# A change to a kernel

A Trainium2 kernel in raw Bass. Each change is traced through the code before it is run; then its result is given, and at the end why.

## The inputs

From the reference program:

~~~python
D_MODEL = 1024
BATCH = 1
SEQ = 256
DEPTH = 2
HEAD_DIM = 64
RWKV_DIM = 3 * D_MODEL // 8
CONV_DIM = D_MODEL // 4
ATTN_DIM = D_MODEL - RWKV_DIM - CONV_DIM
RWKV_HEADS = RWKV_DIM // HEAD_DIM
CONV_GROUPS = CONV_DIM // HEAD_DIM
ATTN_HEADS = ATTN_DIM // HEAD_DIM
DECAY_LORA = 32
ICLR_LORA = 32
VRES_LORA = 16
GATE_LORA = 64
RWKV_IN = 3 * RWKV_DIM + DECAY_LORA + ICLR_LORA + GATE_LORA
CONV_IN = 3 * CONV_DIM
ATTN_IN = 3 * ATTN_DIM
N_IN = RWKV_IN + CONV_IN + ATTN_IN
CONV_WIDTH = 3
DILATED_PATTERNS = ((128, 1), (512, 4), (2048, 16))
ATTN_BLOCK = 128
DIL_SPAN = ATTN_BLOCK * 16
ROPE_THETA = 10000.0
D_FF = 3584
N_EXPERTS = 8
TOP_K = 2
MOE_BLOCK = 128
N_DENSE = (DEPTH + 1) // 2
N_MOE = DEPTH // 2
NORM_EPS = 1e-6
GN_EPS = 64e-5
kernel_name = 'hybrid_rwkv7_shortconv_dilatedattn_moe'
~~~

The reference program's inputs, by name, type and shape:

~~~text
x: float32 [1, 256, 1024]
mix_norm: float32 [2, 1024]
w_in: float32 [2, 1024, 3200]
tshift_mu: float32 [2, 1280]
vres_w_in: float32 [1, 1024, 16]
vres_mu: float32 [1, 16]
vres_v0: float32 [1, 384]
vres_v2: float32 [1, 16, 384]
decay_w0: float32 [2, 384]
decay_w2: float32 [2, 32, 384]
iclr_a0: float32 [2, 384]
iclr_a2: float32 [2, 32, 384]
gate_g2: float32 [2, 64, 384]
k_k: float32 [2, 384]
k_a: float32 [2, 384]
r_k: float32 [2, 6, 64]
ln_x_w: float32 [2, 384]
ln_x_b: float32 [2, 384]
conv_w: float32 [2, 3, 256]
conv_out_norm: float32 [2, 4, 64]
q_norm: float32 [2, 64]
k_norm: float32 [2, 64]
attn_out_norm: float32 [2, 6, 64]
w_o: float32 [2, 1024, 1024]
ffn_norm: float32 [2, 1024]
dense_wg: float32 [1, 1024, 3584]
dense_wu: float32 [1, 1024, 3584]
dense_wd: float32 [1, 3584, 1024]
router: float32 [1, 1024, 8]
moe_wg: float32 [1, 8, 1024, 3584]
moe_wu: float32 [1, 8, 1024, 3584]
moe_wd: float32 [1, 8, 3584, 1024]
~~~

## The kernel

This version passes the check below. Parts that the changes do not touch are left out, as marked.

~~~python
from contextlib import ExitStack
import numpy as np
import concourse.bass as bass
from concourse import mybir
F32 = mybir.dt.float32
F32R = mybir.dt.float32r
I32 = mybir.dt.int32
U8 = mybir.dt.uint8
ALU = mybir.AluOpType
ACT = mybir.ActivationFunctionType
AX = mybir.AxisListType
P = 128
D = 1024
T = 256
L = 2
KT = D // P
# ... lines 17 to 23 left out
C = 64
# ... lines 25 to 32 left out
NORM_EPS = 1e-6
# ... lines 34 to 38 left out
for _name, _n in (("ident", P), ("ones", P), ("pair", P), ("rot", P), ("cos", T), ("sin", T), ("strict", C),
                  ("incl", C), ("eye", C), ("bias", 3 * P), ("iota", P), ("tri", P), ("selin", 6 * SEL_ROWS), ("selout", 6 * P)):
# ... lines 41 to 51 left out
def constant_tables():
# ... lines 53 to 57 left out
    put("ident", np.eye(P))
    put("ones", np.ones((P, P)))
# ... lines 60 to 79 left out
    bias = np.where(seen > 0, np.log(np.maximum(seen, 1)), -1e30)
    put("bias", np.concatenate([bias[:P, :P], bias[P:, :]], axis=1))
# ... lines 82 to 98 left out
def decoder_trunk(nc, x, consts, masks, params, lora, vres_v2, w_in, vres_w, w_o, dense_wg, dense_wu, dense_wd,
                  router, moe_wg, moe_wu, moe_wd, out):
    with ExitStack() as ctx:
        def sem(name):
            return ctx.enter_context(nc.semaphore(name))
        ring = ctx.enter_context(nc.sbuf_tensor("ring", [P, SLOTS, HALF], F32))
        ARENA = 26100
        arena = ctx.enter_context(nc.sbuf_tensor("arena", [P, ARENA], F32))
        mask8 = ctx.enter_context(nc.sbuf_tensor("mask8", [P, 12 * C], U8))
# ... lines 108 to 114 left out
        da_hi = ctx.enter_context(nc.sbuf_tensor("da_hi", [P, 4 * T], F32R))
        da_lo = ctx.enter_context(nc.sbuf_tensor("da_lo", [P, 4 * T], F32R))
        psum = ctx.enter_context(nc.psum_tensor("bank", [P, 8, 512], F32))
        bank = [psum[:, b, :] for b in range(8)]
        h_hi, h_lo = (a[:, :].rearrange("p (k t) -> p k t", k=KT) for a in (acts_hi, acts_lo))
        xg_hi, xg_lo = (a[:, 0:KT * P] for a in (acts_hi, acts_lo))
        at_hi, at_lo = (a[:, KT * P:KT * T].rearrange("p (b n) -> p b n", b=2) for a in (acts_hi, acts_lo))
        class Region:
            def __init__(self, ap, size):
                self.ap, self.size, self.at = ap, size, 0
            def take(self, n):
                a = self.at
                self.at += n
                assert self.at <= self.size, (self.at, self.size)
                return self.ap[:, a:a + n]
        keep = Region(arena[:, :], ARENA)
        cst = keep.take(N_CONST)
        prm = keep.take(L * N_PARAM)
        lora_w = keep.take(L * RW).rearrange("p (l n) -> p l n", l=L)
        v2w = keep.take(RW)
        vres_wt = keep.take(KT * 16).rearrange("p (k n) -> p k n", k=KT)
# ... lines 136 to 143 stand in the diff
        v_att = keep.take(2 * RW).rearrange("p (b n) -> p b n", b=2)
        v_first = keep.take(NRT * T).rearrange("p (i t) -> p i t", i=NRT)
        w65 = keep.take(NRT * NC * (C + 1)).rearrange("p (i c t) -> p i c t", i=NRT, c=NC)
        QUAD = 2 * NRT * C
        ALL = 2 * QUAD
        gram = [keep.take(ALL) for _ in range(4)]
        inv_w, a_gate, tmp1, tmp2 = [g.rearrange("p (i t) -> p i t", i=NRT) for g in gram]
        g_gate = keep.take(NRT * T).rearrange("p (i t) -> p i t", i=NRT)
        bonus = keep.take(NRT * T).rearrange("p (i t) -> p i t", i=NRT)
        tok_all = keep.take(4 * RW)
        lora_in = keep.take(T)
        pv = keep.take(T)
        state = arena[:, keep.at - 2 * T:keep.at - 2 * T + NRT * HD].rearrange("p (i v) -> p i v", i=NRT)
        head_rn = keep.take(T)
        sq_qk = keep.take(6 * T).rearrange("p (k t) -> p k t", k=6)
        o_tok = sq_qk.rearrange("p k t -> p (k t)")[:, 0:2 * RW].rearrange("p (b h d) -> p b h d", b=2, h=HEADS)
        o_sq = sq_qk.rearrange("p k t -> p (k t)")[:, 2 * RW:4 * RW].rearrange("p (b h d) -> p b h d", b=2, h=HEADS)
        probs = [keep.take(3 * P) for _ in range(2)]
        assert keep.at <= ARENA
        kk = tok_all[:, 0:2 * RW].rearrange("p (i t) -> p i t", i=NRT)
        sig_w = tok_all[:, 2 * RW:4 * RW].rearrange("p (i t) -> p i t", i=NRT)
        aT = hT[:, 0:3, :]
        bT = hT[:, 3:6, :]
# ... lines 167 to 182 left out
        x_tok = moe.take(2 * D).rearrange("p (b d) -> p b d", b=2)
        h_tok = moe.take(2 * D).rearrange("p (b d) -> p b d", b=2)
# ... lines 185 to 194 left out
        mask_in = sq_qk.rearrange("p k t -> p (k t)")[:, 0:12 * C]
        gated_all = gated.rearrange("p b e s -> p (b e s)")
        yg = gated_all[:, D:2 * D]
# ... lines 198 to 207 left out
        def spread(ap, n):
            return ap.rearrange("p (a m) -> p a m", a=1).to_broadcast([ap.shape[0], n, ap.shape[1]])
        def stretch(ap, n):
            return ap.rearrange("p (m a) -> p m a", a=1).to_broadcast([ap.shape[0], ap.shape[1], n])
# ... lines 212 to 221 left out
            return ap[e:e + HD, h // 2, c * C:(c + 1) * C]
        def by_six(ap):
            return ap.rearrange("p (a t) -> p a t", t=C)
        def half(ap, e):
            return ap[:, e * QUAD:(e + 1) * QUAD]
        ident = const("ident")
        ones = const("ones")
        selin = const("selin").rearrange("p (t m) -> p t m", t=6)
        selout = const("selout", SEL_ROWS).rearrange("p (t m) -> p t m", t=6)
        lmask = mask8[:, :].rearrange("p (a l m) -> p a l m", a=2, l=6)
        eye = const("eye")
        x_in = sem("x_in")
        ident_in = sem("ident_in")
        consts_in = sem("consts_in")
        inputs_in = sem("inputs_in")
        ring_in = [sem(f"ring_in{s}") for s in range(SLOTS)]
        hi_ready = sem("hi_ready")
        lo_ready = sem("lo_ready")
        pc_free = sem("pc_free")
        x_turned = sem("x_turned")
        x_kept = sem("x_kept")
# ... lines 243 to 248 stand in the diff
        unit_kept = sem("unit_kept")
        lora_ready = sem("lora_ready")
        vres_shifted = sem("vres_shifted")
        lora_act = sem("lora_act")
        lora_done = sem("lora_done")
        lora_kept = sem("lora_kept")
        cs_ready = sem("cs_ready")
        w_ready = sem("w_ready")
        hs_sq = sem("hs_sq")
        hs_sum = sem("hs_sum")
        hs_rec = sem("hs_rec")
        hs_root = sem("hs_root")
        hs_bc = sem("hs_bc")
        hs_used = sem("hs_used")
        qk_sq = sem("qk_sq")
        bonus_in = sem("bonus_in")
        bonus_sum = sem("bonus_sum")
        bonus_ready = sem("bonus_ready")
        rw_ready = sem("rw_ready")
        rot_done = sem("rot_done")
        rope_ready = sem("rope_ready")
# ... lines 270 to 353 left out
        dve_step = sem("dve_step")
# ... lines 355 to 393 left out
        slot_of, count_of, before = [], [], []
# ... lines 395 to 418 left out
        SUM_BANKS = (7, 5, 3, 5)
        WO_BANKS = (0, 1, 6, 7)
        TURN_AT = 2
        N_INPUTS = 5
# ... lines 423 to 481 left out
        def _(pool):
            pool_steps = [0]
            def then(ins):
                pool_steps[0] += 1
                ins.then_inc(pool_step, 1)
                pool.wait_ge(pool_step, pool_steps[0])
            def convolution(l):
# ... lines 489 to 494 left out
                for back in (1, 2):
                    for i in range(2):
                        then(pool.tensor_scalar(conv_tmp[:, back:T], cu[:, i, 0:T - back],
                                                param(l, "conv_w", 2 * (2 - back) + i), None, ALU.mult))
                        then(pool.tensor_tensor(cy[:, i, back:T], cy[:, i, back:T], conv_tmp[:, back:T], ALU.add))
# ... lines 500 to 510 left out
                                       ALU.mult).then_inc(raw_masked, 1)
                convolution(l)
                pool.wait_ge(tt_done, 10 * l + 10)
                pool.memset(y_cross[0:C, 0:RW], 0.0).then_inc(yc_zero, 1)
        @block.tensor
        def _(pe):
            def mm(out_, lhsT, rhs, start=True, stop=True):
                return pe.matmul(out_, lhsT, rhs, start=start, stop=stop)
            pe.wait_ge(x_in, 16)
            pe.wait_ge(ident_in, 16)
            for i in range(4):
                for k in range(2):
                    for b in range(2):
                        c0 = k * T + b * P
                        last = pe.transpose(bank[i][:, c0:c0 + P], x_tok[:, b, (2 * i + k) * P:(2 * i + k + 1) * P],
                                            ident)
                        if i == k == b == 0:
                            last.then_inc(pc_free, PIECES)
                last.then_inc(x_turned, 1)
            def three(out_, a_hi, a_lo, b_hi, b_lo, first, final, **kw):
                pe.matmul(out_, a_hi, b_hi, start=first, stop=False, **kw)
                pe.matmul(out_, a_hi, b_lo, start=False, stop=False, **kw)
# ... lines 533 to 544 stand in the diff
                    last = mm(bank[b][0:SEL_ROWS, 0:T], selin[:, t, :], sq, t == 0, t == len(tiles) - 1)
                last.then_inc(hs_sum, 1)
            def head_spread(n, n_tiles, banks):
                pe.wait_ge(hs_root, n + 1)
                for t in range(n_tiles):
                    last = mm(bank[banks[t // 2]][:, t % 2 * T:t % 2 * T + T], selout[:, t, :],
                              head_rn[0:SEL_ROWS, :])
                last.then_inc(hs_bc, 1)
            def project(l, place, kind, n, first, final, u):
                g = UNIT0[l] + u
                ch = CHUNKS[place]
                ns = [halves[("in", l, ch, hf)] for hf in range(2)]
                if first and ch in SPLIT_IN:
                    pe.wait_ge(lo_ready, IN0[l, ch] + 4)
                    pe.wait_ge(h_low, KT * (2 * l + 1))
                elif first:
                    for m in ns:
                        pe.wait_ge(ring_in[slot_of[m]], count_of[m])
                if g >= 4:
                    pe.wait_ge(unit_kept, g - 3)
                b = bank[g % 4]
                for k in range(KT):
# ... lines 567 to 573 left out
                    elif kind == "cm":
                        c0 = n % 4 * P
                        last = mm(b[:, 0:T], w[:, c0:c0 + P], hT[:, k, :], k == 0, k == KT - 1)
                    elif kind == "vres":
                        last = mm(b[0:16, 0:T], vres_wt[:, k, :], hT[:, k, :], k == 0, k == KT - 1)
                    else:
                        h = hT[:, k, n * P:(n + 1) * P]
                        if kind == "va":
                            last = mm(b[:, 0:T], h, w[:, 2 * P:4 * P], k == 0, k == KT - 1)
                        else:
                            last = mm(b[:, 0:P], h, w[:, 0:P], k == 0, k == KT - 1)
                last.then_inc(unit_done, 1)
            def lora_product(kind, l, banks):
                for i in range(NRT):
                    o = bank[banks[i // 2]][:, i % 2 * T:i % 2 * T + T]
                    cols = slice(i * P, (i + 1) * P)
                    if kind == "v":
                        last = mm(o, v2w[0:16, cols], pv[0:16, :])
                    else:
                        r0, r1 = {"w": (0, 32), "a": (32, 64), "g": (64, 128)}[kind]
                        last = mm(o, lora_w[r0:r1, l, cols], lora_in[r0:r1, :])
# ... lines 595 to 599 left out
            def out_product(l, j, tiles, first, final):
                for m in (2 * j, 2 * j + 1):
                    for k in tiles:
                        w = half_cols(slot_of[halves[("o", l, m // 4, k // 4)]])[:, k % 4, m % 4 * P:(m % 4 + 1) * P]
                        last = pe.matmul(bank[WO_BANKS[j]][:, m % 2 * T:(m % 2 + 1) * T], w, pT[:, y_tiles[k], :],
                                         start=first and m % 2 == 0 and k == tiles[0],
                                         stop=final and k == tiles[-1], skip_group_check=True)
                return last
            def token_major(src, u, b):
                for i in range(NRT):
                    last = pe.transpose(bank[b][:, i * P:(i + 1) * P], src[:, i, u * P:(u + 1) * P], ident)
                last.then_inc(tok_done, 1)
            def recurrence(l):
                kT, vT, rT = pT[:, 3:6, :], pT[:, 6:9, :], pT[:, 0:3, :]
                def gram_product(x1, x2, b0):
                    for u in range(2):
                        for i in range(NRT):
                            for c in (2 * u, 2 * u + 1):
                                for h in (2 * i, 2 * i + 1):
                                    q = c % 2 * C
                                    last = mm(bank[b0 + h % 2][q:q + C, (u * NRT + i) * C:(u * NRT + i + 1) * C],
                                              feature_block(x1, h, c), feature_block(x2, h, c))
                    last.then_inc(gram_done, 1)
                def chunk_products(e, b, lhs, rhs):
                    for u in range(2):
                        for i in range(NRT):
                            for c in (2 * u, 2 * u + 1):
                                h, q = 2 * i + e, c % 2 * C
                                last = mm(bank[b][q:q + C, (u * NRT + i) * C:(u * NRT + i + 1) * C],
                                          block_of(lhs, h, c), block_of(rhs, h, c))
                    return last
                def token_products(u, b, lhs, rhs):
                    for h in range(HEADS):
                        for c in (2 * u, 2 * u + 1):
                            q = c % 2 * C
                            last = mm(bank[b][q:q + C, h * HD:(h + 1) * HD], block_of(lhs, h, c),
# ... lines 636 to 686 left out
                for u in range(2):
                    for h in range(HEADS):
                        for q in range(2):
                            c, e = 2 * u + q, h % 2 * HD
                            at = (u * NRT + h // 2) * C
                            last = mm(bank[q][e:e + HD, at:at + C], token_block(tok_a, h, c), block_of(invT, h, c))
                last.then_inc(ta_done, 1)
                def state_terms(c, lhs, rhs, start, stop):
                    for h in range(HEADS):
                        e = h % 2 * HD
                        last = pe.matmul(bank[4][e:e + HD, h // 2 * HD:(h // 2 + 1) * HD], token_block(lhs, h, c),
                                         token_block(rhs, h, c), start=start and h < 2, stop=stop,
                                         skip_group_check=True)
                    return last
                def outputs(chunks):
                    for h in range(HEADS):
                        for c in chunks:
                            q = c % 2 * C
                            mm(bank[(5, 2)[c // 2]][q:q + C, h * HD:(h + 1) * HD], block_of(gram[3], h, c),
                               token_block(tok_v, h, c), True, False)
                        for c in chunks:
                            q = c % 2 * C
                            last = mm(bank[(5, 2)[c // 2]][q:q + C, h * HD:(h + 1) * HD], block_of(gram[2], h, c),
                                      token_block(u_tok, h, c), False, True)
                    return last
                def from_state(c):
                    q = c % 2 * C
                    for src, b, done in ((ta_t, 6, u_done), (rT, 0, yc_done)):
                        for h in range(HEADS):
                            i, e = h // 2, h % 2 * HD
                            last = mm(bank[b + h % 2][q:q + C, i * HD:(i + 1) * HD],
# ... lines 718 to 759 left out
                for j in range(4):
# ... lines 761 to 763 left out
                    if j == 1:
                        pe.wait_ge(yn_ready, l + 1)
                        for u in range(2):
                            for i in range(NRT):
                                at = i % 2 * T + u * P
                                last = pe.transpose(bank[4 + i // 2][:, at:at + P],
                                                    y_tok[:, u * RW + i * P:u * RW + (i + 1) * P], ident)
                        last.then_inc(yt_done, 1)
            def scores(l, h):
# ... lines 773 to 779 left out
                mm(bank[2][:, 0:P], qT[r, h // 2, 0:P], kT[r, h // 2, 0:P])
                mm(bank[2][:, P:3 * P], qT[r, h // 2, P:T], kT[r, h // 2, :]).then_inc(sc_done, 1)
            def turn_probs(l, h):
# ... lines 783 to 786 left out
                for b in range(3):
                    last = pe.transpose(bank[3][:, b * P:(b + 1) * P], probs[a % 2][:, b * P:(b + 1) * P], ident)
                last.then_inc(tp_done, 1)
            def times_v(l, h):
# ... lines 791 to 793 left out
                mm(bank[3][:, 384:448], probs_t[:, 0:P], v_att[:, 0, cols])
                mm(bank[3][:, 448:512], probs_t[:, P:2 * P], v_att[:, 0, cols], True, False)
                mm(bank[3][:, 448:512], probs_t[:, 2 * P:3 * P], v_att[:, 1, cols], False, True).then_inc(pv_done, 1)
            def turn_output(l):
                pe.wait_ge(on_ready, l + 1)
                for b in range(2):
                    for i in range(NRT):
                        last = pe.transpose(bank[6 + b][:, i * P:(i + 1) * P],
                                            o_tok[:, b, 2 * i:2 * i + 2, :].rearrange("p h d -> p (h d)"), ident)
                last.then_inc(ot_done, 1)
            for l in range(L):
# ... lines 805 to 808 left out
                for u, unit in enumerate(us):
# ... lines 810 to 816 left out
                    if at == ("cm", 8):
                        pe.wait_ge(hs_used, 3 * l + 1)
                        for i in range(6):
                            last = mm(bank[5 + i // 2][:, i % 2 * T:i % 2 * T + T], const("rot"), pT[:, 16 + i, :])
                        last.then_inc(rot_done, 1)
                    if at == ("cm", 0):
                        pe.wait_ge(rope_ready, l + 1)
                        pe.wait_ge(lora_act, l + 1)
                        pe.wait_ge(inputs_in, 16 * N_INPUTS)
# ... lines 826 to 830 left out
                        if l:
                            pe.wait_ge(lora_kept, LORA0[l] + 2)
                            pe.wait_ge(vres_shifted, l)
                            lora_product("v", l, (6, 7))
                    if at == ("cm", 7):
                        pe.wait_ge(lora_kept, LORA0[l] + LORAS[l])
                        pe.wait_ge(hs_sq, 2 * l + 1)
                        head_sum(3 * l + 1, [tmp1[:, i, :] for i in range(NRT)], 4)
                    if at == ("cm", 13):
                        head_spread(3 * l + 1, 3, (5, 6))
                    if at == ("cm", 14):
                        pe.wait_ge(bonus_in, l + 1)
                        for i in range(NRT):
                            last = mm(bank[(4, 7)[i // 2]][:, i % 2 * T:i % 2 * T + T], const("pair"), tmp2[:, i, :])
                        last.then_inc(bonus_sum, 1)
                recurrence(l)
                pe.wait_ge(y_out, l + 1)
                for j in range(4):
                    out_product(l, j, RWKV, False, True).then_inc(wo_done, 1)
                    if j:
                        sum_squares(2 * l + 1, 2 * j - 2)
# ... lines 852 to 857 stand in the diff
                            pe.wait_ge(ds_done if kind == "g" else da_ready, j)
                        for q in range(4):
                            pe.wait_ge(lo_ready, DENSE0 + 4 * place_of[(kind, j)] + q + 1)
                            for i in range(2):
                                k = 2 * q + i
                                if kind == "g" and j == 0:
                                    pe.wait_ge(h_low, KT + k + 1)
                                for t in range(4):
                                    ws = slice(i * CW + t * P, i * CW + (t + 1) * P)
                                    last_ = three_w(bank[(0 if kind == "g" else 2) + t // 2][:, t % 2 * T:t % 2 * T + T],
                                                    w_hi[:, q, ws], w_lo[:, q, ws], h_hi[:, k, :], h_lo[:, k, :],
                                                    k == 0 and t % 2 == 0, k == KT - 1)
                            last_.then_inc(pc_free, 1)
                    def down(j):
                        pe.wait_ge(da_low, j + 1)
                        for q in range(4):
                            pe.wait_ge(lo_ready, DENSE0 + 4 * place_of[("d", j)] + q + 1)
                            for dt in range(KT):
                                ws = slice(dt * P, (dt + 1) * P)
                                last_ = three_w(bank[4 + dt // 2][:, dt % 2 * T:dt % 2 * T + T],
                                                w_hi[:, q, ws], w_lo[:, q, ws],
# ... lines 879 to 882 left out
                    def three_w(*a):
                        return three(*a, skip_group_check=True)
# ... lines 885 to 890 left out
            for b in range(2):
                for k in range(KT):
                    if b == 0:
                        pe.wait_ge(h_ready, KT * (2 * L - 1) + k + 1)
                    last = mm(bank[0][:, b * NE:(b + 1) * NE], hT[:, k, b * P:(b + 1) * P], router_w[:, k, :],
                              k == 0, k == KT - 1)
            last.then_inc(logit_done, 1)
            for f in range(8):
                src, b, hf = (hT, xT)[f // 4], f // 2 % 2, f % 2
                if f >= 4:
                    pe.wait_ge(act_turned, f - 3)
                for i in range(4):
                    last = pe.transpose(bank[4 + f % 4][:, i * P:(i + 1) * P], src[:, 4 * hf + i, b * P:(b + 1) * P],
                                        ident)
                last.then_inc(pe_turned, 1)
            sel = small[:, 0:16]
            pe.wait_ge(route_sel, 1)
            mm(bank[1][:, 0:8], const("tri"), sel[:, 0:8])
            mm(bank[1][:, 8:16], const("tri"), sel[:, 8:16], True, False)
            mm(bank[1][:, 8:16], ones, sel[:, 0:8], False, True)
            mm(bank[1][:, 16:24], ones, sel[:, 0:8], True, False)
            mm(bank[1][:, 16:24], ones, sel[:, 8:16], False, True).then_inc(rank_done, 1)
            def moe_pass(p):
                def turn_combine():
                    pe.wait_ge(gated_ready, p + 1)
                    pe.wait_ge(act_turned, 8)
                    for f in range(4):
                        if f >= 2:
                            pe.wait_ge(cb_kept, 4 * p + f - 1)
                        for i in range(2):
                            for b in range(2):
                                c0 = i * T + b * P
                                last_ = pe.transpose(bank[6 + f % 2][:, c0:c0 + P], gated[:, b, 2 * f + i, :], ident)
                        last_.then_inc(cb_done, 1)
                def gather(e, at1):
                    for f in range(2):
                        for i in range(4):
                            k = 4 * f + i
                            for b in range(2):
                                last_ = mm(bank[1 + 2 * f][:, i * P:(i + 1) * P], h_tok[:, b, k * P:(k + 1) * P],
# ... lines 931 to 944 left out
                def turn(j, at1):
# ... lines 946 to 950 left out
                    for i in range(4):
                        last_ = pe.transpose(bank[6][:, i * P:(i + 1) * P], act_b[j % 2][:, i * P:(i + 1) * P],
                                             ident)
# ... lines 954 to 963 left out
                def scatter(at1):
                    pe.wait_ge(yg_kept, at1 * 2 + 2)
                    pe.wait_ge(cbe_ready, at1 + 1)
                    for f in range(4):
                        b, hf = f // 2, f % 2
                        mm(bank[(6, 7, 4, 5)[f]][:, :], combine_e[:, b * P:(b + 1) * P],
# ... lines 970 to 1004 left out
        def _(act):
            steps = [0]
            def then(ins):
                steps[0] += 1
                ins.then_inc(act_step, 1)
                act.wait_ge(act_step, steps[0])
            def copy(o, i, **kw):
                return act.activation(o, i, ACT.Copy, **kw)
            act.dma_start(mask_in, masks).then_inc(inputs_in, 16)
            act.dma_start(lora_w, lora.rearrange("l p n -> p l n")).then_inc(inputs_in, 16)
            act.dma_start(v2w[0:16, :], vres_v2).then_inc(inputs_in, 16)
            act.dma_start(vres_wt, vres_w.rearrange("(k p) n -> p k n", p=P)).then_inc(inputs_in, 16)
            act.dma_start(router_w, router.rearrange("(k p) n -> p k n", p=P)).then_inc(inputs_in, 16)
            for i in range(4):
                act.wait_ge(x_turned, i + 1)
                copy(xT[:, 2 * i:2 * i + 2, :].rearrange("p k t -> p (k t)"), bank[i][:, :]).then_inc(x_kept, 1)
            def high_h(n):
                for k in range(KT):
                    act.wait_ge(h_ready, KT * n + k + 1)
                    copy(h_hi[:, k, :], hT[:, k, :]).then_inc(h_high, 1)
            def split_in(l, ch):
                for q in range(4):
                    n = halves[("in", l, ch, q // 2)]
                    if q % 2 == 0:
                        act.wait_ge(ring_in[slot_of[n]], count_of[n])
                    copy(w_hi[:, q, :], ring[:, slot_of[n], q % 2 * PIECE:(q % 2 + 1) * PIECE]).then_inc(hi_ready, 1)
            def norm(n, ready, between=None):
                done, base, tiles = ready
                for i in range(KT // tiles):
                    act.wait_ge(done, base + i + 1)
                    ks = slice(tiles * i, tiles * (i + 1))
# ... lines 1036 to 1043 stand in the diff
            def keep_unit(l, u, kind, n):
                g = UNIT0[l] + u
                act.wait_ge(unit_done, g + 1)
                b = bank[g % 4]
                if kind == "cm":
                    ins = copy(pT[:, n, :], b[:, 0:T])
                elif kind == "vres":
                    ins = copy(pv[0:16, :], b[0:16, 0:T])
                elif kind == "va":
                    ins = copy(v_att[:, n, 0:2 * P], b[:, 0:2 * P])
                else:
                    ins = copy(v_att[:, n, 2 * P:3 * P], b[:, 0:P])
                ins.then_inc(unit_kept, 1)
            def keep_lora(l, n, o, banks, func, bias):
                act.wait_ge(lora_done, LORA0[l] + n + 1)
                for i in range(NRT):
                    src = bank[banks[i // 2]][:, i % 2 * T:i % 2 * T + T]
                    if bias:
                        last = act.activation(o[:, i, :], src, func, bias=param(l, bias, i))
                    else:
                        last = copy(o[:, i, :], src)
                last.then_inc(lora_kept, 1)
            def recurrence(l):
# ... lines 1067 to 1114 left out
                act.activation(small[:, 96:108], small[:, 96:108], ACT.Sqrt).then_inc(on_root, 1)
                root(3 * l + 2)
                act.wait_ge(bonus_ready, l + 1)
                for i in range(NRT):
                    last = act.activation(bonus[:, i, :], bonus[:, i, :], ACT.Identity, bias=param(l, "ln_b", i))
                last.then_inc(bonus_biased, 1)
                act.wait_ge(gn_rec, l + 1)
                act.activation(small[:, 64:76], small[:, 64:76], ACT.Sqrt).then_inc(gn_root, 1)
            def exponentials(l, h):
                a = HEADS * l + h
                act.wait_ge(mx_ready, a + 1)
                for b, cols in enumerate((slice(0, P), slice(P, 3 * P))):
                    pr = probs[a % 2][:, cols]
                    at_ = 2 * (a % 2) + b
                    last = act.activation(pr, pr, ACT.Exp, bias=small[:, 80 + at_:81 + at_],
                                          accum_out=small[:, 84 + at_:85 + at_])
# ... lines 1131 to 1135 left out
                for q in range(4):
                    n = halves[(kind, 0, j, q // 2)]
                    if q % 2 == 0:
                        act.wait_ge(ring_in[slot_of[n]], count_of[n])
                    act.wait_ge(pc_free, 4 * place_of[(kind, j)] + q + 1)
                    copy(w_hi[:, q, :], ring[:, slot_of[n], q % 2 * PIECE:(q % 2 + 1) * PIECE]).then_inc(
                        hi_ready, 1)
            def split(kind, j, at1, pieces=range(4)):
                for q in pieces:
                    c = 4 * place_of[(kind, j)] + q
                    h = c // 2
                    if q % 2 == 0:
                        act.wait_ge(ring_in[e_slot[h]], at1 * (16 * FILLS) + e_count[h])
                    act.wait_ge(pc_free, at1 * PIECES_E + (PIECES_E + c + 1))
                    raw = ring[:, e_slot[h], c % 2 * PIECE:(c % 2 + 1) * PIECE]
                    copy(w_hi[:, q, :], raw).then_inc(hi_ready, 1)
            for l in range(L):
                norm(2 * l, (x_ffn, 0, 2) if l else (x_kept, 0, 2))
                high_h(2 * l)
                us = units(l)
                for u, (_, kind, n, _, _) in enumerate(us):
                    keep_unit(l, u, kind, n)
                    if (kind, n) == ("cm", 21):
                        act.wait_ge(unit_kept, kept(l, "cm", 21))
                        act.activation(sq_qk, pT[:, 16:22, :], ACT.Square).then_inc(qk_sq, 1)
                    if (kind, n) == ("va", 1):
                        root(3 * l)
                        split_in(l, 2)
                    if (kind, n) == ("cm", 11):
                        act.wait_ge(lora_ready, l + 1)
                        act.activation(lora_in[0:32, :], lora_in[0:32, :], ACT.Tanh)
                        act.activation(lora_in[64:128, :], lora_in[64:128, :], ACT.Sigmoid).then_inc(lora_act, 1)
                        split_in(l, 1)
                    if (kind, n) == ("cm", 1):
                        act.wait_ge(consts_in, 32)
                        keep_lora(l, 0, sig_w, (4, 5), ACT.Sigmoid, "w0")
                        keep_lora(l, 1, a_gate, (6, 7), ACT.Sigmoid, "a0")
                    if (kind, n) == ("cm", 3):
                        keep_lora(l, 2, g_gate, (4, 5), ACT.Copy, None)
                        if l:
                            keep_lora(l, 3, bonus, (6, 7), ACT.Sigmoid, "vres_v0")
                    if (kind, n) == ("cm", 5):
                        act.wait_ge(cs_ready, l + 1)
                        then(act.activation(inv_w.rearrange("p i (c t) -> p i c t", c=NC), w65[:, :, :, 1:C + 1],
                                            ACT.Exp, scale=DECAY))
                        act.activation(w65, w65, ACT.Exp, scale=-DECAY).then_inc(w_ready, 1)
                    if (kind, n) == ("cm", 12):
                        root(3 * l + 1)
# ... lines 1184 to 1266 left out
            with act.If(over_full > 0):
                moe_pass(1)
            act.wait_ge(moe_done, 1)
            act.dma_start(out.rearrange("(b p) d -> p b d", p=P), x_tok).then_inc(out_done, 16)
            act.wait_ge(out_done, 16)
        @block.vector
        def _(dve):
            steps = [0]
            def then(ins):
                steps[0] += 1
                ins.then_inc(dve_step, 1)
                dve.wait_ge(dve_step, steps[0])
            TT = dve.tensor_tensor
            TS = dve.tensor_scalar
            STT = dve.scalar_tensor_tensor
            def split_in(l, ch):
                for q in range(4):
                    n = halves[("in", l, ch, q // 2)]
                    dve.wait_ge(hi_ready, IN0[l, ch] + q + 1)
                    TT(w_lo[:, q, :], ring[:, slot_of[n], q % 2 * PIECE:(q % 2 + 1) * PIECE],
                       w_hi[:, q, :].bitcast(F32), ALU.subtract).then_inc(lo_ready, 1)
            def h_low_part(n, k):
# ... lines 1289 to 1300 stand in the diff
                    if n == 1 and k:
# ... lines 1302 to 1307 stand in the diff
                t_ = t_[:, 0:n, :]
                then(TS(t_[0:rows, :, 0:1], p_[0:rows, :, 0:1], -1.0, None, ALU.mult))
                then(TT(t_[0:rows, :, 1:T], p_[0:rows, :, 0:T - 1], p_[0:rows, :, 1:T], ALU.subtract))
                for i in range(n):
                    o = p_[0:rows, i, :] if o_ is None else o_
                    ins = STT(o, t_[0:rows, i, :], mu(i)[0:rows, :], p_[0:rows, i, :], ALU.mult, ALU.add)
                return ins
            def head_factor(n, b, first, second, ops):
                dve.wait_ge(hs_sum, n + 1)
                then(TS(head_rn[0:SEL_ROWS, :], bank[b][0:SEL_ROWS, 0:T], first, second, *ops))
                dve.reciprocal(head_rn[0:SEL_ROWS, :], head_rn[0:SEL_ROWS, :]).then_inc(hs_rec, 1)
            def recurrence(l):
                def copied(ap, mask, b):
                    return dve.copy_predicated(by_six(ap), spread(mask, 6), by_six(bank[b][:, 0:QUAD]))
                def masked(n, e, mask, b):
                    return TT(by_six(half(gram[n], e)), by_six(bank[b][:, 0:QUAD]), spread(const(mask), 6), ALU.mult)
                dve.wait_ge(inv_init, 2 * l + 2)
                dve.wait_ge(gram_done, 5 * l + 2)
                for e in range(2):
                    masked(0, e, "strict", 4 + e)
                    copied(half(inv, e), lmask[:, 0, 0, :], 6 + e).then_inc(inv_ready, 1)
                for e in range(2):
# ... lines 1330 to 1349 left out
                for q in range(2):
                    TS(ta_t.rearrange("p i (u q t) -> p u i q t", u=2, q=2)[:, :, :, q, :],
# ... lines 1352 to 1354 left out
                def state_update(c):
                    ci = 3 * l + c
                    dve.wait_ge(st_done, ci + 1)
                    end = w65[:, :, c, C:C + 1].to_broadcast([P, NRT, HD])
                    terms = bank[4][:, 0:NRT * HD].rearrange("p (i v) -> p i v", i=NRT)
                    if c:
                        then(TT(state_tmp, terms, state, ALU.add))
# ... lines 1362 to 1365 left out
                def add_u(c):
# ... lines 1367 to 1371 left out
                    TT(by_parity(u_tok), psum[q:q + C, 6:8, 0:NRT * HD].rearrange("p e (i d) -> p e i d", i=NRT),
                       by_parity(p1), ALU.add).then_inc(u_ready, 1)
# ... lines 1374 to 1383 left out
                head_factor(3 * l + 2, 3, 1.0 / HD, NORM_EPS, (ALU.mult, ALU.add))
# ... lines 1385 to 1392 left out
                for b in range(2):
                    for i in range(NRT):
                        last = TS(pT[:, 16 + i, b * P:(b + 1) * P], bank[6 + b][:, i * P:(i + 1) * P],
# ... lines 1396 to 1398 left out
                mean, var = small[:, 108:120], small[:, 64:76]
# ... lines 1400 to 1402 left out
                for u in range(2):
                    cols = slice(u * RW, (u + 1) * RW)
                    last = TT(y_tok[:, cols], bank[(5, 2)[u]][:, 0:RW], y_cross[:, cols], ALU.add)
                then(last)
                then(dve.tensor_reduce(mean, y3, AX.X, ALU.add))
                then(TS(mean, mean, 1.0 / HD, None, ALU.mult))
# ... lines 1409 to 1411 left out
                then(dve.tensor_reduce(var, sq3, AX.X, ALU.add))
                then(TS(var, var, 1.0 / HD, GN_EPS, ALU.mult, ALU.add))
                dve.reciprocal(var, var).then_inc(gn_rec, 1)
# ... lines 1415 to 1418 left out
                for i in range(NRT):
                    last = STT(pT[:, i, :], bank[4 + i // 2][:, i % 2 * T:(i % 2 + 1) * T], param(l, "ln_w", i),
                               bonus[:, i, :], ALU.mult, ALU.add)
# ... lines 1422 to 1424 left out
            def largest_score(l, h):
                a = HEADS * l + h
                pr = probs[a % 2]
                nmax = small[:, 80 + 2 * (a % 2):82 + 2 * (a % 2)]
# ... lines 1429 to 1431 left out
                STT(pr, bank[2][:, 0:3 * P], HD ** -0.5, const("bias"), ALU.mult, ALU.add).then_inc(sc_read, 1)
# ... lines 1433 to 1435 left out
                TS(nmax, nmax, -1.0, None, ALU.mult).then_inc(mx_ready, 1)
            def keep_output(l, h):
# ... lines 1438 to 1440 left out
                then(dve.reciprocal(small[:, 88 + at_:90 + at_], small[:, 84 + at_:86 + at_]))
                dve.wait_ge(pv_done, a + 1)
                for b in range(2):
                    last = TS(o_tok[:, b, h, :], bank[3][:, 384 + b * HD:384 + (b + 1) * HD],
                              small[:, 88 + at_ + b:89 + at_ + b], None, ALU.mult)
                last.then_inc(o_ready, 1)
                dve.wait_ge(o_ready, a + 1)
            out_ss = small[:, 96:108]
            o12 = o_tok.rearrange("p b h d -> p (b h) d")
            def output_squares(l):
                s12 = o_sq.rearrange("p b h d -> p (b h) d")
                then(TT(s12, o12, o12, ALU.mult))
                then(dve.tensor_reduce(out_ss, s12, AX.X, ALU.add))
                then(TS(out_ss, out_ss, 1.0 / HD, NORM_EPS, ALU.mult, ALU.add))
                dve.reciprocal(out_ss, out_ss).then_inc(on_rec, 1)
            def dense_split(kind, j):
                for q in range(4):
                    n = halves[(kind, 0, j, q // 2)]
                    dve.wait_ge(hi_ready, DENSE0 + 4 * place_of[(kind, j)] + q + 1)
                    TT(w_lo[:, q, :], ring[:, slot_of[n], q % 2 * PIECE:(q % 2 + 1) * PIECE],
                       w_hi[:, q, :].bitcast(F32), ALU.subtract).then_inc(lo_ready, 1)
            def split(kind, j, at1, pieces=range(4)):
                for q in pieces:
                    c = 4 * place_of[(kind, j)] + q
# ... lines 1465 to 1470 stand in the diff
                norm(2 * l, l, "mix_norm")
                rT, kT, vT = pT[:, 0:3, :], pT[:, 3:6, :], pT[:, 6:9, :]
                for k in range(KT):
                    h_low_part(2 * l, k)
                head_factor(3 * l, 4, 1.0 / HD, NORM_EPS, (ALU.mult, ALU.add))
                split_in(l, 2)
                dve.wait_ge(hs_bc, 3 * l + 1)
                for i in range(6):
                    last = STT(pT[:, 16 + i, :], pT[:, 16 + i, :], param(l, "q_g" if i < 3 else "k_g"),
                               bank[5 + i // 2][:, i % 2 * T:i % 2 * T + T], ALU.mult, ALU.mult)
                last.then_inc(hs_used, 1)
                dve.wait_ge(rot_done, l + 1)
                for i in range(3):
                    TT(sq_qk[:, 2 * i:2 * i + 2, :], bank[5 + i][:, :].rearrange("p (i t) -> p i t", i=2),
                       spread(const("sin"), 2), ALU.mult)
                qk = pT[:, 16:22, :]
                then(TT(qk, qk, spread(const("cos"), 6), ALU.mult))
                TT(qk, qk, sq_qk, ALU.add).then_inc(rope_ready, 1)
                dve.wait_ge(unit_kept, kept(l, "cm", 9))
                shift(l, pT[:, 9:10, :], lambda i: param(l, "mu", 9), tmp1, lora_in).then_inc(lora_ready, 1)
                dve.wait_ge(lora_ready, l + 1)
# ... lines 1492 to 1501 left out
                for i in range(NRT):
                    for c in range(NC):
                        last = dve.tensor_tensor_scan(w65[:, i, c, 1:C + 1], const("ones")[:, 0:C],
                                                      sig_w[:, i, c * C:(c + 1) * C], 0.0, ALU.mult, ALU.add)
# ... lines 1506 to 1508 left out
                for i in range(NRT):
                    last = TS(kk[:, i, :], kT[:, i, :], param(l, "k_k", i), None, ALU.mult)
# ... lines 1511 to 1513 left out
                for i in range(NRT):
                    last = TS(tmp2[:, i, :], a_gate[:, i, :], 1.0, param(l, "k_a", i), ALU.subtract, ALU.mult)
                then(last)
                for i in range(NRT):
                    last = STT(kT[:, i, :], tmp2[:, i, :], 1.0, kT[:, i, :], ALU.add, ALU.mult)
# ... lines 1519 to 1528 left out
                then(TS(head_rn[0:SEL_ROWS, :], bank[4][0:SEL_ROWS, 0:T], 1e-24, None, ALU.max))
                dve.reciprocal(head_rn[0:SEL_ROWS, :], head_rn[0:SEL_ROWS, :]).then_inc(hs_rec, 1)
                dve.wait_ge(unit_kept, kept(l, "cm", 7))
                then(shift(l, vT, lambda i: param(l, "mu", 6 + i), tmp1))
                if l == 0:
                    then(TS(v_first, vT, 1.0, None, ALU.mult))
                else:
# ... lines 1536 to 1538 left out
                    then(TT(vT, vT, tmp1, ALU.add))
# ... lines 1540 to 1554 left out
                for j in range(4):
                    dve.wait_ge(wo_done, 4 * l + j + 1)
                    two = xT[:, 2 * j:2 * j + 2, :]
                    TT(two, two, bank[WO_BANKS[j]][:, :].rearrange("p (k t) -> p k t", k=2), ALU.add).then_inc(
# ... lines 1559 to 1566 left out
                if l == 0:
# ... lines 1568 to 1593 left out
                    for i in range(4):
                        TT(xT[:, 2 * i:2 * i + 2, :], xT[:, 2 * i:2 * i + 2, :],
                           bank[4 + i][:, :].rearrange("p (k t) -> p k t", k=2), ALU.add).then_inc(x_ffn, 1)
                    dve.wait_ge(x_ffn, 4)
            def cols(at, n=16):
                return small[:, at:at + n]
# ... lines 1600 to 1607 left out
            then(TS(logits, bank[0][:, 0:16], 1.0, None, ALU.mult))
            def largest(value, hot):
                then(dve.tensor_reduce(value, per(logits), AX.X, ALU.max))
                then(TT(per(cand), per(logits), stretch(value, NE), ALU.not_equal))
                then(STT(per(cand), per(cand), float(NE), iota8, ALU.mult, ALU.add))
# ... lines 1613 to 1615 left out
            then(STT(logits, first, -3e38, logits, ALU.mult, ALU.add))
            largest(top2, second)
            TT(sel, first, second, ALU.add).then_inc(route_sel, 1)
            TT(e2, top2, top1, ALU.subtract).then_inc(route_act, 1)
            dve.wait_ge(rank_done, 1)
            then(STT(rank, bank[1][:, 0:16], 1.0, sel, ALU.add, ALU.mult))
            TS(rank, rank, -1.0, None, ALU.add)
            then(dve.tensor_reduce(cmax, bank[1][:, 16:24], AX.X, ALU.max))
            TS(flag[:, :], cmax, float(P), None, ALU.is_gt).then_inc(flag_ready, 1)
            dve.wait_ge(flag_ready, 1)
            def work_out_gates():
                dve.wait_ge(route_exp, 1)
                then(TS(g1, e2, 1.0, None, ALU.add))
                then(dve.reciprocal(g1, g1))
# ... lines 1630 to 1632 left out
                then(TT(gates, gates, cand, ALU.add))
            def moe_pass(p):
                if p:
                    then(TS(rank, rank, -float(P), None, ALU.add))
# ... lines 1637 to 1658 left out
                def add(at1):
                    for f in range(4):
# ... lines 1661 to 1663 left out
                        TT(o, o, bank[(6, 7, 4, 5)[f]][:, :], ALU.add).then_inc(sct_added, 1)
                def expert(e, at1, last_one):
# ... lines 1666 to 1685 left out
                    add(at1)
# ... lines 1687 to 1701 left out
            dve.memset(small[:, 0:1], 0.0).then_inc(moe_done, 1)
_OUT = "out"
def kernel(**inputs):
# ... lines 1705 to 1735 left out
    result = nc.dram_tensor(_OUT, (T, D), F32, kind="ExternalOutput").ap()
    decoder_trunk(nc, *aps, result)
    r = run_bass_kernel_spmd(nc, [feed], core_ids=[0])
    return r.results[0][_OUT].reshape(1, T, D)
~~~

## The check

Each version is built for the chip and then run in the instruction-level simulator with its race detector on. The run must end, and the outputs must be finite and agree with the reference within bounds. A version can fail by a data race, a semaphore race, a deadlock, NaN or inf, wrong values, a read of memory that it has not written, or a refusal by the build. The simulator fills memory that was never written with NaN and refuses most reads of bytes that still belong to an earlier tile. The race detector takes semaphore waits and drains, with what follows from them, as order. Queue order serves between TensorE's matmuls and transposes, except in the row-tile case below; on another engine it does not order a compute instruction's write after an earlier compute instruction's read, whatever the distance. It also counts as data races, when nothing orders them, two engines on one PSUM bank and 32-partition quadrant, reads included; two matmuls from different row tiles of one tiling mode into one bank and quadrant; and two Pool instructions in which different Q7 cores both read or both write the same 16 partitions, the cores being counted from each operand's start partition. A wait on an engine's compute instruction covers its earlier compute instructions. Most reads of SBUF or PSUM bytes last written under another tensor's name are refused, padding included.

## Change 1, to the kernel above

~~~diff
--- before.py
+++ after.py
@@ -136,8 +136,8 @@
         router_w = keep.take(KT * NE).rearrange("p (k n) -> p k n", k=KT)
         xT = keep.take(KT * T).rearrange("p (k t) -> p k t", k=KT)
         hT = keep.take(KT * T).rearrange("p (k t) -> p k t", k=KT)
-        rn = keep.take(T)
         small = keep.take(320)
+        rms, eps = small[:, 300:302], small[:, 302:303]
         top_gap = small[:, 160:162]
         phase = keep.at
         pT = keep.take(22 * T).rearrange("p (k t) -> p k t", k=22)
@@ -243,6 +243,8 @@
         sq_ready = sem("sq_ready")
         ss_ready = sem("ss_ready")
         ms_ready = sem("ms_ready")
+        rt_ready = sem("rt_ready")
+        eps_set = sem("eps_set")
         rn_ready = sem("rn_ready")
         h_ready = sem("h_ready")
         unit_done = sem("unit_done")
@@ -533,12 +535,20 @@
                 return pe.matmul(out_, a_lo, b_hi, start=False, stop=final, **kw)
             def sum_squares(n, k):
                 pe.wait_ge(sq_ready, KT * n + k + 1)
-                last = mm(bank[SUM_BANKS[n]][:, 0:T], ones, hT[:, k, :], k == 0, k == KT - 1)
+                for b in range(2):
+                    last = pe.matmul(bank[SUM_BANKS[n]][:, b:b + 1], hT[:, k, b * P:(b + 1) * P], ones[:, 0:1],
+                                     start=k == b == 0, stop=k == KT - 1, skip_group_check=True)
                 if k == KT - 1:
                     last.then_inc(ss_ready, 1)
+            def spread_rms(n):
+                pe.wait_ge(ms_ready, n + 1)
+                for b in range(2):
+                    last = mm(bank[SUM_BANKS[n]][:, T + b * P:T + (b + 1) * P], rms[:, b:b + 1].to_broadcast([P, P]), ident)
+                last.then_inc(rn_ready, 1)
             def norm(n):
                 for k in range(KT):
                     sum_squares(n, k)
+                spread_rms(n)
             conv_sq = [pT[:, 14, :], pT[:, 15, :]]
             def head_sum(n, tiles, b):
                 for t, sq in enumerate(tiles):
@@ -852,6 +862,7 @@
                         sum_squares(2 * l + 1, 2 * j - 1)
                 sum_squares(2 * l + 1, KT - 2)
                 sum_squares(2 * l + 1, KT - 1)
+                spread_rms(2 * l + 1)
                 if l == 0:
                     def columns(kind, j):
                         if j:
@@ -1036,8 +1047,9 @@
                     act.activation(hT[:, ks, :], xT[:, ks, :], ACT.Square).then_inc(sq_ready, tiles)
                     if between and i == KT // tiles // 2:
                         between()
-                act.wait_ge(ms_ready, n + 1)
-                act.activation(rn, rn, ACT.Sqrt).then_inc(rn_ready, 1)
+                act.wait_ge(ss_ready, n + 1)
+                act.wait_ge(eps_set, 1)
+                act.activation(rms, bank[SUM_BANKS[n]][:, 0:2], ACT.Sqrt, bias=eps, scale=1.0 / D).then_inc(rt_ready, 1)
             def root(n):
                 act.wait_ge(hs_rec, n + 1)
                 act.activation(head_rn[0:SEL_ROWS, :], head_rn[0:SEL_ROWS, :], ACT.Sqrt).then_inc(hs_root, 1)
@@ -1289,12 +1301,9 @@
                 dve.wait_ge(h_high, KT * n + k + 1)
                 TT(h_lo[:, k, :], hT[:, k, :], h_hi[:, k, :].bitcast(F32), ALU.subtract).then_inc(h_low, 1)
             def norm(n, l, gain):
-                dve.wait_ge(ss_ready, n + 1)
-                then(TS(rn, bank[SUM_BANKS[n]][:, 0:T], 1.0 / D, NORM_EPS, ALU.mult, ALU.add))
-                dve.reciprocal(rn, rn).then_inc(ms_ready, 1)
-                if n == 0:
-                    dve.wait_ge(inputs_in, 16 * N_INPUTS)
-                    then(dve.tensor_copy(mask8[:, :], mask_in))
+                rn = bank[SUM_BANKS[n]][:, T:2 * T]
+                dve.wait_ge(rt_ready, n + 1)
+                dve.reciprocal(rms, rms).then_inc(ms_ready, 1)
                 dve.wait_ge(rn_ready, n + 1)
                 for k in range(KT):
                     STT(hT[:, k, :], xT[:, k, :], param(l, gain, k), rn, ALU.mult, ALU.mult).then_inc(h_ready, 1)
@@ -1302,6 +1311,9 @@
                         h_low_part(n, k - 1)
                 if n == 1:
                     h_low_part(n, KT - 1)
+                if n == 0:
+                    dve.wait_ge(inputs_in, 16 * N_INPUTS)
+                    then(dve.tensor_copy(mask8[:, :], mask_in))
                 dve.wait_ge(h_ready, KT * (n + 1))
             def shift(l, p_, mu, t_, o_=None, rows=P):
                 n = p_.shape[1]
@@ -1465,6 +1477,7 @@
                     dve.wait_ge(hi_ready, at1 * PIECES_E + (MOE0 + c + 1))
                     raw = ring[:, e_slot[c // 2], c % 2 * PIECE:(c % 2 + 1) * PIECE]
                     TT(w_lo[:, q, :], raw, w_hi[:, q, :].bitcast(F32), ALU.subtract).then_inc(lo_ready, 1)
+            dve.memset(eps, NORM_EPS).then_inc(eps_set, 1)
             dve.wait_ge(ident_in, 16)
             dve.wait_ge(consts_in, 32)
             for l in range(L):
~~~

### Trace

1. The hunks, in order.
- Allocation: `rn` (256 columns) goes; `rms` is `small[:, 300:302]` and `eps` is `small[:, 302:303]`.
- Semaphores: `rt_ready` and `eps_set` are new.
- PE: `sum_squares` writes columns 0 and 1 of the sum bank; `spread_rms` writes columns 256..511; `norm` calls it.
- PE: `spread_rms(2 * l + 1)` follows the interleaved sums.
- ACT: the Sqrt reads the sum bank, writes `rms` and increments `rt_ready`.
- DVE `norm`: reciprocal on `rms`; `rn` is now PSUM; the `inputs_in` wait and the mask copy leave this spot.
- DVE `norm`: that wait and copy reappear after the `h_ready` loop.
- DVE: a memset of `eps`.

2. Space and ownership. The arena shrinks by 256 columns. `small` has 320 columns, and printed uses reach 162. The `cols(at)` offsets in the left-out routing lines are not visible, but they run after norm 3, the last use of `rms` and `eps`. `eps` is written by the first DVE instruction, and ACT has `act.wait_ge(eps_set, 1)`. ACT writes `rms` before the reciprocal reads it. Nothing unwritten is read here.

3. Does the two-column sum accumulate correctly? At k=0, b=0, `start` is true: the bits of the whole bank are cleared and column 0 is written. At k=0, b=1, `start` is false: column 1's bit is clear, so it is overwritten. At k=3 both columns add. At k=7 both stop. The Trainium skill's PSUM page describes exactly this rule: one `first_mm` per bank, the other group overwriting where its bit is clear. Column b holds the sum over features of token b*128+m in partition m. The shapes are lhsT [128,128], rhs [128,1], out [128,1]. Correct.

4. Does the spread give the right row? The lhsT is `rms[:, b:b+1]` repeated 128 times and rhs is `ident`, so out[m, n] = rms[n, b] for every m. The columns are 256..383 for b=0 and 384..511 for b=1, inside one bank. The start flag clears bits, not the data in columns 0:2, which ACT has already read. Values: sqrt(sum/1024 + 1e-6), then the reciprocal. This equals the old scale. Sqrt from PSUM with a [P,1] bias is legal for ScalarE. `STT` has one PSUM tensor input, also legal for VectorE.

5. Is the handshake closed? For n=0: PE `ss_ready`=1, ACT Sqrt gives `rt_ready`=1, DVE gives `ms_ready`=1, PE gives `rn_ready`=1, then DVE multiplies. For n=3 the values are all 4. PE's reads of `hT` squares end before `ss_ready`, so DVE's overwrite of `hT` follows through `rt_ready`. The next Sqrt into `rms` waits for `ss_ready` n+2, which PE issues after its earlier spread. No cycle and no shared increment.

6. `rn` stays in PSUM through eight `STT` reads. Does PE touch that bank meanwhile? n=0 is bank 7; the first projections use banks 0..3. n=1 is bank 5; `columns` uses banks 0..3, and `down` waits on `da_low`. n=3 is bank 5; the logits use bank 0 and wait for every `h_ready` before a transpose reaches bank 5. n=2 is bank 3, and units use `bank[g % 4]`. Counting cm 0..21 plus two units each of the two v kinds gives 26 units in layer 0, so layer 1 starts at bank 2; its second unit takes bank 3, after the first has consumed all eight k. `UNIT0` and lines 567 to 573 are left out, so this rests on the count, but nothing printed shows a conflict.

7. The moved mask copy. `mask_in = sq_qk...[:, 0:12 * C]` is the first 768 of the 1536 columns of `sq_qk`. Its writer is the ACT-queue DMA `act.dma_start(mask_in, masks).then_inc(inputs_in, 16)`. Its reader is `dve.tensor_copy(mask8[:, :], mask_in)`. The next writer is ACT's `act.activation(sq_qk, pT[:, 16:22, :], ACT.Square).then_inc(qk_sq, 1)` in layer 0. What now orders that Square after the copy and the DMA?

8. The order before the change: DVE waited for `inputs_in` = 80, copied, and only then issued the multiplies that increment `h_ready` from 1 to 8. PE's projections need `h_ready`, ACT's `keep_unit` needs `unit_done`, and the Square needs `unit_kept`. So the Square followed both the DMA and the copy.

9. The order after: `h_ready` reaches 8, then DVE waits for `inputs_in` 80, copies and waits on its own step. The chain to the Square is h_ready 1..8, `high_h(0)` on ACT, PE projections through ("cm", 21), ACT copies, `unit_kept`, Square. None of these printed waits names `inputs_in` or a DVE increment made after the copy.

10. Could `h_low` close it? For n=0 the `h_low_part` calls are issued after `norm` returns, hence after the copy. PE waits on `h_low` in `project` only when `ch in SPLIT_IN`, beside `lo_ready`. Printed ACT calls are `split_in(l, 2)` after ("va", 1) and `split_in(l, 1)` after ("cm", 11). On ACT, `root(3 * l)` at ("va", 1) needs `hs_rec`, which needs the head sum of the squares, so the Square at ("cm", 21) precedes it. The split weights therefore arrive after the Square, and ("cm", 21), tile 20..21 of chunk 5, cannot be waiting on them. `h_low` does not stand in the chain.

11. Could another wait close it? PE's `pe.wait_ge(inputs_in, 16 * N_INPUTS)` is at ("cm", 0), after `rope_ready`, which itself descends from the Square. ACT never waits on `inputs_in` in the printed lines before the Square; issuing the DMA on its own queue does not order its completion, since the Trainium skill's DMA page says only the full semaphore count does. `head_factor` on DVE comes after the Square. Lines 567 to 573 and 810 to 816 are unseen; the printed lines offer no closing edge.

12. Weighing. The arithmetic, the new semaphore chain and the PSUM use look sound. The mask move drops the only printed edge ordering the mask DMA's write and DVE's read of `mask_in` before ACT's write to `sq_qk`. In time the projections probably leave ample room, so values may be right, but the race detector counts order, not time. The forecast is a data race on those 768 columns, in layer 0, at the Square of q and k.

Verdict before the run: it fails with a data race (chance of passing: 10 in 100).

### Result

The version failed with a data race.

~~~text
RaceCondition: Single-core race (core 0)
WRITE(arena) without proper synchronization with prior op READ(arena) which is DVE instruction #11, but this WRITE is only synchronized with DVE instructions through #10.
Prior Instruction I-11459 : DVE TensorCopy wait:S[inputs_in]>=80 out=[dt.uint8@mask8_set:[[768, 128], [1, 768]]] in=[dt.float32@arena_set+23444:[[26100, 128], [1, 768]]]  update:S[dve_step]++1
Current Instruction I-9249 : ACT Activation wait:S[unit_kept]>=6 out=[dt.float32@arena_set+23444:[[26100, 128], [1, 1536]]] in=[dt.float32@arena_set+12680:[[26100, 128], [1, 1536]], 0, 1, 0] func=ActivationFunctionType.Square  update:S[qk_sq]++1
~~~

## Trying a fix

Step 9 names this fault: the prior read is the mask copy, DVE #11; ACT's Square waits only for `unit_kept` >= 6, covering DVE through #10, the eighth multiply. The Square needs a signal from the copy, which keeps the moved copy behind the multiplies.

~~~diff
--- before.py
+++ after.py
@@ -246,4 +246,5 @@
         rt_ready = sem("rt_ready")
         eps_set = sem("eps_set")
+        mask_kept = sem("mask_kept")
         rn_ready = sem("rn_ready")
         h_ready = sem("h_ready")
@@ -1170,4 +1171,5 @@
                     if (kind, n) == ("cm", 21):
                         act.wait_ge(unit_kept, kept(l, "cm", 21))
+                        act.wait_ge(mask_kept, 1)
                         act.activation(sq_qk, pT[:, 16:22, :], ACT.Square).then_inc(qk_sq, 1)
                     if (kind, n) == ("va", 1):
@@ -1314,5 +1316,6 @@
                 if n == 0:
                     dve.wait_ge(inputs_in, 16 * N_INPUTS)
-                    then(dve.tensor_copy(mask8[:, :], mask_in))
+                    dve.tensor_copy(mask8[:, :], mask_in).then_inc(mask_kept, 1)
+                    dve.wait_ge(mask_kept, 1)
                 dve.wait_ge(h_ready, KT * (n + 1))
             def shift(l, p_, mu, t_, o_=None, rows=P):
~~~

`mask_kept` rises once, when the copy completes, and the copy itself follows `inputs_in` >= 80, so the Square comes after both the DMA write and the read. DVE needs nothing from the Square before the copy, so no cycle arises; layer 1 passes the same count. One more semaphore is needed. The remaining risk is a hidden fault in the PSUM scale, chiefly bank 3 in layer 1 or `small` columns in left-out lines. Chance of passing: 85 in 100.

The patched version passed the check.

The run bears out the forecast: the race is gone and no second fault showed; the patched version was not run on a chip. The patch cures the fault and leaves the copy behind the multiplies. In layer 1 the wait adds nothing. "One more semaphore is needed" is too strong: the copy already incremented `dve_step`.

## Why change 1 failed

The deciding rule comes from the message and the check: accesses by two engines are ordered only by semaphore waits and drains, with what follows from them. Before the change, the copy and its step wait stood ahead of every `h_ready` increment. The Trainium skill's architecture page calls unsynchronized access to the same memory by independent engines a real hazard. On a chip, a late input DMA could let the Square replace the masks before they are copied, or land on the squares; not run.

The trace in hindsight. The forecast was right. Steps 7 to 9 decided it, and steps 10 and 11 ruled out `h_low` and `inputs_in` as closing edges. Step 6 rested on a unit count with `UNIT0` left out, step 10 took its chunk number with `CHUNKS` left out, and step 2 could not see the `cols(at)` offsets. Step 2 is also wrong that the arena shrinks: `ARENA` stays 26100, as the message's stride shows, and `keep` takes 256 columns fewer from it. The patched version keeps the new sums, the spread through PSUM and the `small` columns and passes, which settles the doubts of steps 2 and 6 for the check; the message, in which the Square is synchronized only through the eighth multiply, bears out step 10 on `h_low`. The message confirms the DVE read against the Square; the DMA write that step 12 adds is not named there and is likely.

To carry over. When a read of bytes that are written again later is moved past the increments that other engines wait on, trace whether the next writer of those bytes still waits, directly or through other engines, on that read or on something ordered after it.
